# A change to a kernel

A Trainium2 kernel in raw Bass. Each change is traced through the code before it is run; then its result is given, and at the end why.

## The inputs

From the reference program:

~~~python
D_MODEL = 1024
BATCH = 1
SEQ = 256
DEPTH = 2
D_POOL = D_MODEL // 2
POOL_WINDOWS = (2, 4, 8, 16)
N_POOL_GROUPS = len(POOL_WINDOWS)
POOL_GROUP = D_POOL // N_POOL_GROUPS
D_ATTN = D_MODEL // 2
HEAD_DIM = 64
N_HEADS = D_ATTN // HEAD_DIM
DILATED_PATTERNS = ((128, 1), (512, 4), (2048, 16))
Q_BLOCK = 128
D_IN = D_POOL + 3 * D_ATTN
D_FF = 2816
N_EXPERTS = 8
TOP_K = 2
D_FF_EXPERT = 3584
EPS = 1e-6
N_DENSE = (DEPTH + 1) // 2
N_MOE = DEPTH // 2
D_MIX = D_MODEL
N_HEADS_A = 4
N_HEADS_B = 4
N_HEADS_C = D_MIX // HEAD_DIM - N_HEADS_A - N_HEADS_B
ROPE_DIM = HEAD_DIM // 4
ROPE_THETA = 500000.0
MOBA_BLOCK = 256
MOBA_TOPK = 3
DSA_TOPK = 256
IDX_HEADS = 8
IDX_DIM = 64
N_MOD = 9
RMS_EPS = 1e-6
NEG = -1e30
D_IN_2 = sum(SPLIT_SIZES)
_drawn_inputs = setup_inputs
def setup_inputs(seed=0):
    out = dict(first_inputs(seed))
    for name, value in second_inputs(seed + 1).items():
        if name != "x":
            out[name + "_2"] = value
    return out
def setup_inputs(seed=0):
    import zlib
    import numpy as np
    out = dict(_drawn_inputs(seed))
    spreads = {}
    factors = {'b_ada_2': 2.671, 'norm_g_2': 2.771, 'qk_g_2': 8.0, 'out_g_2': 4.263}
    for name, (base, spread) in spreads.items():
        noise = np.random.default_rng([zlib.crc32(name.encode()), seed]).standard_normal(out[name].shape)
        drawn = base * np.exp(spread * noise) if base else spread * noise
        out[name] = __import__('jax').numpy.asarray(drawn.astype(out[name].dtype))
    for name, factor in factors.items():
        out[name] = (out[name] * factor).astype(out[name].dtype)
    return out
~~~

## The kernel

This version passes the check below. Parts that the changes do not touch are left out, as marked.

~~~python
from contextlib import ExitStack
import concourse.bass as bass
import numpy as np
from concourse import mybir
P = 128
T = 256
D = 1024
KB = D // P
TT = T // P
D_FF = 2816
D_FFX = 3584
NE = 8
IDX = 8
NS = 4
TILE = 3072
FB = TILE // KB // P
COLS = FB * P
HD = 64
# ... lines 19 to 21 left out
TAKEN = -3e38
TOPK = min(256, T // 4)
# ... lines 24 to 36 stand in the diff
OUTP = -(-KB // FB)
FF = D_FF // P
FX = D_FFX // P
ADA_PER = 2 * MODB // 4
# ... lines 41 to 43 left out
STREAM = [IN1, OUTP, FF, IN1, OUTP, NE * FX] + [FF, IN2, OUTP, FF] * 2
STARTS = [sum(STREAM[:i]) for i in range(len(STREAM) + 1)]
N_TILES = STARTS[-1]
IN_STAGE = (0, 3, 7, 11)
FFN_STAGE = (2, 5, 6, 9, 10, 13)
MOE_STAGE = 5
# ... lines 50 to 52 left out
CAT_ORDER = (0, 1, 2, 3, 4, 5, 6, 7), (4, 5, 6, 7, 0, 1, 2, 3)
CAT_FIRST = 4, 6
# ... lines 55 to 58 left out
SPLITS = [STARTS[i] - (STREAM[MOE_STAGE] if i > MOE_STAGE else 0) for i in range(len(STREAM) + 1)]
SPLIT_INPUTS = ["n0", "c0", "n1", "n2", "c1", "n5", "n6", "c2", "n7", "n8", "n9", "c3", "n10"]
# ... lines 61 to 78 left out
def build(nc, x_in, wstream, astream, crow, wpool, wrouter, vectors, consts, out):
# ... lines 80 to 83 left out
    AX = mybir.AxisListType.X
    ctx = ExitStack()
    with ctx:
        def sb(name, shape, dtype=fp32):
# ... lines 88 to 95 left out
        cat = hT
        a_parts = sb("a_parts", [P, 2, KB, T], fp32r)
        a_hi, a_lo = a_parts[:, 0], a_parts[:, 1]
        sq = sb("sq", [P, KB, T])
        proj = sb("proj", [P, 21, T])
# ... lines 101 to 103 left out
        vtok = sb("vtok", [P, TT, 1032])
# ... lines 105 to 107 left out
        sm2 = (sm, sq[:, 4:8, :])
        pT = sb("pT", [P, 4, TT, P])
        small = sb("small", [P, 64])
        rope_t = branch[:, 0:4 * T].rearrange("p (i b t) -> p i b t", i=2, b=2)
        cat_sq = branch[:, 0:KB * T].rearrange("p (k t) -> p k t", k=KB)
# ... lines 113 to 128 left out
        zeros = branch[:, 0:D]
# ... lines 130 to 153 left out
        def C(name):
            a, w = CONST[name]
            return cst[:, a:a + w]
        def V(name, i=0, n=None):
            a, w = VEC[name]
            return vec[:, a + i:a + i + (n or 1)]
        ps = ctx.enter_context(nc.psum_tensor("ps", [P, 8, 512], fp32))
        Y = ps[:, 0:4, :].rearrange("p b (h t) -> p (b h) t", h=2)
# ... lines 162 to 165 left out
        split_ready = sem("split_ready")
        split_used = sem("split_used")
        ah_ready = sem("ah_ready")
        as_ready = sem("as_ready")
# ... lines 170 to 174 left out
        consts_loaded = sem("consts_loaded")
# ... lines 176 to 190 left out
        y_done = sem("y_done")
# ... lines 192 to 200 left out
        in_copied = sem("in_copied")
        d_ready = sem("d_ready")
        z_ready = sem("z_ready")
        z_copied = sem("z_copied")
        s_ready = sem("s_ready")
        s_used = sem("s_used")
        max_ready = sem("max_ready")
        exp_ready = sem("exp_ready")
        p_ready = sem("p_ready")
        pt_ready = sem("pt_ready")
        pt_copied = sem("pt_copied")
        o_ready = sem("o_ready")
        o_copied = sem("o_copied")
        csq_ready = sem("csq_ready")
        css_ready = sem("css_ready")
        cat_root = sem("cat_root")
        cat_ready = sem("cat_ready")
# ... lines 218 to 275 left out
        spread_ready = sem("spread_ready")
# ... lines 277 to 293 left out
        def after(engine, name, instruction):
            counts[name] += 1
            instruction.then_inc(chain[name], 1)
            engine.wait_ge(chain[name], counts[name])
# ... lines 298 to 314 left out
        UNITS_BEFORE = [0]
# ... lines 316 to 322 left out
        for tiles in IN_TILES:
            units = []
            for i, (kind, j) in enumerate(tiles):
                n = FB if kind == "f" else TT
# ... lines 327 to 333 stand in the diff
        not_last = {}
        n_ready = 0
# ... lines 336 to 339 left out
        def wait_unit(engine, m, u):
            i, last = unit_tile(m, u)
            if last:
                engine.wait_ge(split_used, i + 1)
# ... lines 344 to 360 left out
        Y_COUNT = {}
        done = 0
        for stage in Y_STAGE:
# ... lines 364 to 397 left out
        def _(pool):
# ... lines 399 to 416 left out
            def ada_rest(g):
                at = g * ADA_PER
                with nc.gpsimd.Fori(1, ADA_PER // ADA_SLOTS) as r:
                    for i in range(ADA_SLOTS):
                        pool.wait_ge(ada_used, r * ADA_SLOTS + (at + i - ADA_SLOTS + 1))
# ... lines 422 to 428 stand in the diff
                for i, step in enumerate((1, 2, 4, 8)):
                    dst = win[i % 2]
# ... lines 431 to 437 left out
                    src = dst
# ... lines 439 to 519 left out
        def _(act):
# ... lines 521 to 592 left out
            def split_input(name, src, ready, before):
                for k in range(KB):
                    act.wait_ge(ready, before + k + 1)
                    nc.scalar.activation(a_hi[:, k, :], src[:, k, :], ACT.Copy).then_inc(ah_ready, 1)
            def hi(stage, i, a, b):
                act.wait_ge(tile_in[(STARTS[stage] + i) % NS], 16 * ((STARTS[stage] + i) // NS + 1))
                q = SPLITS[stage] + i
                nc.scalar.activation(w_hi[:, q % 2, a:b], ring[:, (STARTS[stage] + i) % NS, a:b], ACT.Copy)\
                    .then_inc(hi_ready, 1)
            def hi_tile(stage, i):
                if i < STREAM[stage]:
                    for h in range(2):
                        hi_half(stage, i, h)
            def hi_half(stage, i, h):
# ... lines 607 to 613 stand in the diff
            def in_copies(m, first=0, end=None):
                stage = IN_STAGE[m]
                for n, (i, kind, at, last) in list(enumerate(UNITS[m // 2]))[first:end]:
                    bank = unit_bank(m, n)
                    wait_unit(act, m, n)
                    if kind == "v":
                        cols, (v, tt) = IN_COLS[m // 2], at
                        a, b = sum(cols[:v]), sum(cols[:v + 1])
# ... lines 622 to 632 stand in the diff
                            hi_tile(stage, i + 2)
                        elif m >= 2 and i + 2 == STREAM[stage]:
# ... lines 635 to 637 left out
            def between_units(m, n):
                if n == 7:
                    act.wait_ge(in_copied, UNITS_BEFORE[m] + 8)
# ... lines 641 to 646 left out
                for i in INDEX_JOBS.get(n, ()):
                    nk, at = P * (i // 8 + 1), 16 * (m - 2) + i
                    act.wait_ge(il_ready, at + 1)
                    if at >= 8:
# ... lines 651 to 671 stand in the diff
                            ACT.Copy).then_inc(pt_copied, 1)
# ... lines 673 to 694 stand in the diff
                    inverse_root(proj[:, 14, :], proj[:, 14, :], SS[:, 0:T], V("eps"), 1.0 / 512)\
                        .then_inc(cat_root, 1)
                else:
                    inverse_root(sq[0:16, 0, :], sq[0:16, 0, :], SS[0:16, 0:T], vec[0:16, EPS_AT:EPS_AT + 1])\
                        .then_inc(root_ready, 1)
            def second_root(m):
                act.wait_ge(css_ready, 2 * m + 2)
                if m < 2:
                    inverse_root(proj[:, 15, :], proj[:, 15, :], ps[:, 7, 0:T], V("eps"), 1.0 / 512)\
                        .then_inc(cat_root, 1)
# ... lines 705 to 707 left out
            def cat_hi(m, part):
                for p in part:
                    k = CAT_ORDER[m // 2][p]
                    act.wait_ge(cat_ready, KB * m + p + 1)
                    nc.scalar.activation(a_hi[:, k, :], cat[:, k, :], ACT.Copy).then_inc(ah_ready, 1)
            def cat_norm(m):
# ... lines 714 to 742 stand in the diff
                for h in range(10):
                    n = 8 * (m - 2) + h
# ... lines 745 to 753 left out
                    if h > 1:
# ... lines 755 to 758 left out
                        nc.scalar.activation(st_a[g % 4], st_d[:, g % 2, 1, :], ACT.Exp,
                                             scale=-1.0).then_inc(a_exp, 1)
                        if h % 2 and h >= 5:
                            copy_sticks(m, (h - 2) // 2 - 1)
                def between(i):
                    if i == 0:
                        copy_sticks(m, 3)
                        act.wait_ge(co_copied, 4 * (m - 1))
                        nc.scalar.activation(cat_sq[:, 4:8, :], cat[:, 4:8, :], ACT.Square, scale=HD ** -0.5)\
                            .then_inc(csq_ready, 1)
                    if i in (1, 2):
# ... lines 770 to 776 stand in the diff
                nc.scalar.activation(cat[:, 4 + pair, :], ps[:, 4 + pair % 2, 0:T], ACT.Copy)\
                    .then_inc(co_copied, 1)
            def ffn(f, n):
                base, stage = chunks_before(f), FFN_STAGE[f]
                q0, i0 = SPLITS[stage], STARTS[stage]
# ... lines 782 to 934 left out
        def _(dve):
# ... lines 936 to 963 left out
                def scaled(k):
                    if n < 4:
                        g = V("norm_ffn" if n % 2 else "norm_mix", (n // 2) * KB + k)
                        nc.vector.scalar_tensor_tensor(hT[:, k, :], xT[:, k, :], g, norm_s[:, 1, :],
                                                       ALU.mult, ALU.mult).then_inc(h_ready, 1)
                    else:
                        by = both[:, 2 * KB + k:2 * KB + k + 1] if n == 5 else gs[:, n - 5, k:k + 1]
                        nc.vector.scalar_tensor_tensor(sq[:, k, :], xT[:, k, :], by, norm_s[:, 1, :],
                                                       ALU.mult, ALU.mult).then_inc(normed, 1)
# ... lines 973 to 1005 left out
            def lo(stage, i, a, b, n, free):
                dve.wait_ge(hi_ready, n + 1)
                q = (SPLITS[stage] + i) % 2
                nc.vector.tensor_tensor(w_lo[:, q, a:b], ring[:, (STARTS[stage] + i) % NS, a:b],
                                        w_hi[:, q, a:b], ALU.subtract).then_inc(split_ready, 1)
                if free:
                    dve.wait_ge(split_ready, n + 1)
                    dve.sem_inc(tile_used, 1)
# ... lines 1014 to 1020 stand in the diff
                        head(early, 0)
                        head(early, 1)
                    last, count = Y_COUNT[Y_STAGE[r], k | 1]
                    dve.wait_ge(split_used if last else y_done, count)
                    if gate is None:
                        ins = nc.vector.tensor_tensor(xT[:, k, :], xT[:, k, :], Y[:, k, :], ALU.add)
                    else:
                        ins = nc.vector.scalar_tensor_tensor(xT[:, k, :], Y[:, k, :],
# ... lines 1029 to 1106 stand in the diff
                tiles = STREAM[IN_STAGE[m]]
                def qk_scaled(blocks):
                    for b in blocks:
                        dve.wait_ge(spread_ready, KB * l + b // 2 + 1)
                        nc.vector.scalar_tensor_tensor(proj[:, b, :], proj[:, b, :],
                                                       qkg[:, 4 * l + b // 2:4 * l + b // 2 + 1],
                                                       ps[:, 4 + b // 2 % 2, (b % 2) * T:(b % 2 + 1) * T],
                                                       ALU.mult, ALU.mult).then_inc(qk_ready, 1)
# ... lines 1115 to 1350 left out
                def add(i, half, bank):
                    dve.wait_ge(ys_ready, 2 * i + half + 1)
                    x4 = xT[:, 4 * half:4 * half + 4, :]
                    dve.wait_ge(ys_added, 2 * i + half + 1)
                    nc.vector.tensor_tensor(x4, x4, ps[:, bank:bank + 2, :].rearrange("p b (h t) -> p (b h) t", h=2),
                                            ALU.add).then_inc(ys_added, 1)
# ... lines 1357 to 1520 left out
        def _(pe):
# ... lines 1522 to 1526 left out
            def mm3(o, stationary, moving, start, stop):
                mm(o, stationary[0], moving[0], start=start, stop=False, skip_group_check=True)
                mm(o, stationary[0], moving[1], start=False, stop=False, skip_group_check=True)
                return mm(o, stationary[1], moving[0], start=False, stop=stop, skip_group_check=True)
            def parts(stage, i, a, b):
                q = (SPLITS[stage] + i) % 2
                return w_hi[:, q, a:b], w_lo[:, q, a:b]
            def wait_half(stage, i, k):
                if k % (KB // 2) == 0:
                    pe.wait_ge(split_ready, 2 * (SPLITS[stage] + i) + k // (KB // 2) + 1)
            def wait_input(name, k):
                pe.wait_ge(as_ready, KB * SPLIT_INPUTS.index(name) + k + 1)
# ... lines 1539 to 1561 left out
            def inproj(m, n):
                u = UNITS_BEFORE[m]
                stage = IN_STAGE[m]
                for b in range(FB):
                    if u + b >= 4:
                        pe.wait_ge(in_copied, u + b - 3)
                for k in range(KB):
                    wait_head(n, k)
                    for b in range(FB):
                        at = k * COLS + b * P
                        ins = mm3(ps[:, (u + b) % 4, 0:T], parts(stage, 0, at, at + P),
                                  (a_hi[:, k, :], a_lo[:, k, :]), k == 0, k == KB - 1)
                        if k == KB - 1:
# ... lines 1575 to 1582 stand in the diff
                                wait_half(stage, i, k)
                            if kind == "f":
                                a = k * COLS + b * P
                                ins = mm3(ps[:, bank, 0:T], parts(stage, i, a, a + P),
# ... lines 1587 to 1614 stand in the diff
                    pe.wait_ge(qsq_ready, l + 1)
                    head_sums(qss_ready, sq, range(KB))
                for j in ROPE_JOBS.get(n, ()):
# ... lines 1618 to 1621 left out
                    else:
                        pe.wait_ge(in_copied, UNITS_BEFORE[m] + b + w)
# ... lines 1624 to 1637 left out
                for i in INDEX_JOBS.get(n, ()):
# ... lines 1639 to 1648 left out
                        pe.wait_ge(ir_ready, at - 3)
                    elif 2 <= i < 8:
# ... lines 1651 to 1671 stand in the diff
                                  (a_hi[:, k, :], a_lo[:, k, :]), p == 0 and b % 2 == 0, p == KB - 1)
                        if p == KB - 1:
                            ins.then_inc(split_used if Y_COUNT[stage, b][0] else y_done, 1)
# ... lines 1675 to 1685 left out
            def fill(bank, n):
                for _ in range(n):
                    mm(ps[:, bank, 0:T], ones[:, :], C("cos"), start=True, stop=True)
            def scores(u, tt, qb, kb):
                nk = P * (tt + 1)
                if u:
                    pe.wait_ge(s_used, u)
                for h in range(4):
                    r = (h % 2) * HD
                    ins = mm(ps[:, h % 2, (h // 2) * T:(h // 2) * T + nk],
                             proj[r:r + HD, qb + h // 2, tt * P:(tt + 1) * P],
                             proj[r:r + HD, kb + h // 2, 0:nk], start=True, stop=True)
                ins.then_inc(s_ready, 1)
            def turned(u, tt):
                pe.wait_ge(p_ready, u + 1)
                for i in range(4):
                    for kt in range(tt + 1):
                        at = (i % 2) * T + kt * P
                        ins = nc.tensor.transpose(ps[:, 2 + i // 2, at:at + P],
                                                  sm2[u % 2][:, i, kt * P:(kt + 1) * P], C("ident"))
                ins.then_inc(pt_ready, 1)
            def values(u, tt, v0):
                pe.wait_ge(pt_copied, u + 1)
                if u >= 2:
                    pe.wait_ge(o_copied, u - 1)
# ... lines 1711 to 1750 stand in the diff
                    if part < 2:
                        ins = column_sums(SS[:, 0:T], sq[:, 2 * part:2 * part + 2, :], part == 0, part == 1)
# ... lines 1753 to 1757 left out
                elif part < 2:
                    pe.wait_ge(csq_ready, 3 * m + part + 1)
# ... lines 1760 to 1767 left out
            def cat_spread(m, g):
                l = m - 2
                pe.wait_ge(root_ready, 3 * l + g + 2)
                for p in ((0, 1, 2, 3, 4, 5), (6, 7))[g]:
                    k = CAT_ORDER[1][p]
                    ins = mm(ps[:, (0, 1, 7, 6)[p // 2], (k % 2) * T:(k % 2 + 1) * T],
                             C("spread")[0:16, k * P:(k + 1) * P], sq[0:16, g, :], start=True, stop=True)
                    if p % 2:
# ... lines 1776 to 1783 stand in the diff
                             start=first and i == 0, stop=last and i == len(blocks) - 1,
                             skip_group_check=True)
                if last:
                    ins.then_inc(ready, 1)
            def mixer2(m, n):
                l = m - 2
                inproj(m, n)
                pe.wait_ge(in_copied, UNITS_BEFORE[m + 1])
# ... lines 1792 to 1817 left out
                for h in range(10):
# ... lines 1819 to 1824 left out
                    if h < 8:
# ... lines 1826 to 1832 left out
                        mm(a[:, P:T], ones[:, :], spm[:, T:T + P], start=False, stop=True)
                        mm(a[:, T:T + P], C("after"), spm[:, T:T + P], start=True, stop=True)\
# ... lines 1835 to 1841 stand in the diff
                q0 = SPLITS[stage]
                def up(c, r=0):
                    if c > 1:
                        pe.wait_ge(split_ready, r * 2 + (2 * q0 + up_part(c) + 1))
                    if base + c >= 2:
                        pe.wait_ge(hid_ready, r + (base + c - 1))
                    for k, g in [(k, g) for k in range(KB) for g in range(2)] if c < 2 else \
# ... lines 1849 to 1856 left out
                        hi, lo = parts(stage, c, at, at + P)
# ... lines 1858 to 2078 left out
def _proj_tiles(w):
    f = w.shape[1]
# ... lines 2081 to 2086 stand in the diff
    return np.concatenate([gu.reshape(n, P, 2 * D), wd.reshape(n, P, D)], axis=2)
def _col(v):
# ... lines 2089 to 2092 left out
        at, w = CONST[name]
# ... lines 2094 to 2111 left out
    for tt in range(TT):
# ... lines 2113 to 2134 left out
def kernel(**inputs):
# ... lines 2136 to 2139 left out
    at = 0
    def add(tiles):
        nonlocal at
# ... lines 2143 to 2149 stand in the diff
        else:
            for e in range(NE):
# ... lines 2152 to 2165 left out
    cat_g = np.concatenate([np.concatenate([a["pool_scale"][l], a["attn_gain"][l]]) for l in range(2)])
# ... lines 2167 to 2189 left out
~~~

## The check

Each version is built for the chip and then run in the instruction-level simulator with its race detector on. The run must end, and the outputs must be finite and agree with the reference within bounds. A version can fail by a data race, a semaphore race, a deadlock, NaN or inf, wrong values, a read of memory that it has not written, or a refusal by the build. The simulator fills memory that was never written with NaN and refuses most reads of bytes that still belong to an earlier tile.

## Change 1, to the kernel above

~~~diff
--- before.py
+++ after.py
@@ -24,13 +24,14 @@
 MODB = N_MOD * KB
 CAP = 112
 PAIRS = [(b, min(2, 13 - b)) for b in (8, 10, 12, 0, 2, 4, 6)]
-IN1_F, IN1_V = 4, (384, 128)
+IN1_F, IN1_V = 4, (256, 256)
 IN2_F, IN2_V = 7, (384, 384, 264)
 IN1 = IN1_F + len(IN1_V)
 IN2 = IN2_F + len(IN2_V)
 IN_TILES = ([("f", i) for i in range(IN1_F)] + [("v", i) for i in range(len(IN1_V))],
             [("f", i) for i in range(5)] + [("v", 0), ("f", 5), ("f", 6), ("v", 1), ("v", 2)])
 IN_COLS = IN1_V, IN2_V
+QKV_DST = (4, 5, 8, 9, None, None, None, None, 6, 7, 10, 11)
 INDEX_JOBS = {18: (0, 1), 19: (2, 3), 20: (4, 5), 21: (6, 7), 22: (8, 9, 10, 11), 23: (12, 13, 14, 15)}
 ROPE_JOBS = {11: (0, 1), 14: (2,), 16: (3,), 17: (4,), 18: (5,), 19: (6,)}
 SPREAD_JOBS = {12: (0, 1), 15: (2, 3)}
@@ -327,7 +328,20 @@
                 units += [(i, kind, FB * j + b if kind == "f" else (j, b), b == n - 1) for b in range(n)]
             UNITS.append(units)
         def unit_bank(m, n):
-            return n - 10 if m < 2 and n >= IN1_F * FB else (UNITS_BEFORE[m] + n) % 4
+            if m < 2:
+                return n if n < 4 else 4 + n % 2
+            return (UNITS_BEFORE[m] + n) % 4
+        def bank_free(m, n):
+            if m < 2 and n >= 4:
+                return UNITS_BEFORE[m] + n - 1
+            return max(UNITS_BEFORE[m] + n - 3, 1)
+        def tile_half(stage, i, h):
+            w = 2 * D if stage in IN_STAGE[:2] and i >= IN1_F else TILE
+            return h * w // 2, (h + 1) * w // 2
+        def turned_p(u, i, kt):
+            if u % 2 == 0:
+                return pT[:, i, u % 4 // 2, :]
+            return proj[:, i if u % 4 == 1 else (4, 5, 8, 9)[i], kt * P:(kt + 1) * P]
         def unit_tile(m, u):
             i, _, _, last = UNITS[m // 2][u]
             return SPLITS[IN_STAGE[m]] + i, last
@@ -422,7 +436,7 @@
                         pool.dma_start(ada_w[:, i, :], astream[bass.ds(r * ADA_SLOTS + (at + i), 1), :, :]
                                        .rearrange("a p n -> p (a n)")).then_inc(ada_in[i], 16)
             def windows(m):
-                pool.wait_ge(in_copied, UNITS_BEFORE[m] + 4)
+                pool.wait_ge(in_copied, UNITS_BEFORE[m] + 8)
                 if m == 0:
                     pool.wait_ge(consts_loaded, 16 * 3)
                 src = upad
@@ -607,7 +621,7 @@
                 q = SPLITS[stage] + i
                 if q >= 2:
                     act.wait_ge(split_used, q - 1)
-                hi(stage, i, h * TILE // 2, (h + 1) * TILE // 2)
+                hi(stage, i, *tile_half(stage, i, h))
             def hi_outproj(stage):
                 for i in range(2, OUTP):
                     hi_tile(stage, i)
@@ -622,11 +636,12 @@
                         nc.scalar.activation(vtok[:, tt, a:b], ps[:, bank, 0:b - a], ACT.Copy)\
                             .then_inc(in_copied, 1)
                     else:
-                        if m < 2 and at < 4:
-                            dst, scale = upad[:, at, 16:16 + T], 1.0
+                        if m < 2 and 4 <= at < 8:
+                            dst, scale = upad[:, at - 4, 16:16 + T], 1.0
                         else:
-                            isq = (4 <= at < 8) if m < 2 else (13 <= at < 17)
-                            dst, scale = proj[:, at, :], (HD ** -0.5 if isq else 1.0)
+                            isq = at in (0, 1, 8, 9) if m < 2 else (13 <= at < 17)
+                            dst = proj[:, QKV_DST[at] if m < 2 else at, :]
+                            scale = HD ** -0.5 if isq else 1.0
                         nc.scalar.activation(dst, ps[:, bank, 0:T], ACT.Copy, scale=scale).then_inc(in_copied, 1)
                     if last:
                         if i + 2 < STREAM[stage]:
@@ -651,21 +666,28 @@
                         act.wait_ge(ir_used, at - 7)
                     nc.scalar.activation(relu_l[:, i % 8, 0:nk], ps[:, index_bank(i), 0:nk], ACT.Relu)\
                         .then_inc(ir_ready, 1)
-            def softmax_units(m, block0, between):
+            def exps(u):
+                nk, at = P * (u % 2 + 1), 16 * (u % 2)
+                act.wait_ge(max_ready, u + 1)
+                for h in range(4):
+                    nc.scalar.activation(sm2[u % 2][:, h, 0:nk], sm2[u % 2][:, h, 0:nk], ACT.Exp,
+                                         bias=small[:, at + h:at + h + 1],
+                                         accum_out=small[:, at + 4 + h:at + 5 + h]).then_inc(exp_ready, 1)
+            def copy_out(u, b):
+                tt = u % 2
+                act.wait_ge(o_ready, u + 1)
+                nc.scalar.activation(
+                    cat[:, b:b + 2, tt * P:(tt + 1) * P],
+                    ps[:, 4 + u % 2, 0:T].rearrange("p (b t) -> p b t", b=2), ACT.Copy)\
+                    .then_inc(o_copied, 1)
+            def softmax_units(m, between):
                 for i in range(5):
                     if i < 4:
-                        u, nk = 4 * m + i, P * (i % 2 + 1)
-                        act.wait_ge(max_ready, u + 1)
-                        at = 16 * (u % 2)
-                        for h in range(4):
-                            nc.scalar.activation(sm2[u % 2][:, h, 0:nk], sm2[u % 2][:, h, 0:nk], ACT.Exp,
-                                                 bias=small[:, at + h:at + h + 1],
-                                                 accum_out=small[:, at + 4 + h:at + 5 + h]).then_inc(exp_ready, 1)
+                        exps(4 * m + i)
                     if i > 0:
                         u, tt = 4 * m + i - 1, (i - 1) % 2
                         act.wait_ge(pt_ready, u + 1)
-                        if u:
-                            act.wait_ge(o_ready, u)
+                        act.wait_ge(o_ready, u)
                         nc.scalar.activation(
                             pT[:, :, 0:tt + 1, :],
                             ps[:, 2:4, :].rearrange("p b (h k t) -> p (b h) k t", h=2, k=TT)[:, :, 0:tt + 1, :],
@@ -673,22 +695,36 @@
                         if i == 3:
                             first_root(m)
                         between(i)
-                        act.wait_ge(o_ready, u + 1)
-                        b = block0 + 2 * ((i - 1) // 2)
-                        nc.scalar.activation(
-                            cat[:, b:b + 2, tt * P:(tt + 1) * P],
-                            ps[:, 4 + u % 2, 0:T].rearrange("p (b t) -> p b t", b=2), ACT.Copy)\
-                            .then_inc(o_copied, 1)
+                        b = 2 * ((i - 1) // 2)
+                        copy_out(u, b)
                         if tt == 1:
                             act.wait_ge(o_copied, u + 1)
-                            if m < 2:
-                                squares, scale = (proj[:, 12:14, :] if b == 4 else sq[:, 0:2, :]), 1.0
-                            else:
-                                squares, scale = cat_sq[:, b:b + 2, :], HD ** -0.5
-                            nc.scalar.activation(squares, cat[:, b:b + 2, :], ACT.Square, scale=scale)\
-                                .then_inc(csq_ready, 1)
+                            nc.scalar.activation(cat_sq[:, b:b + 2, :], cat[:, b:b + 2, :], ACT.Square,
+                                                 scale=HD ** -0.5).then_inc(csq_ready, 1)
                     else:
                         between(0)
+            def copy_turned(u):
+                act.wait_ge(pt_ready, u + 1)
+                if u % 2 == 0:
+                    dst = pT[:, :, u % 4 // 2, :]
+                    src = ps[:, 2:4, :].rearrange("p b (h k t) -> p (b h) k t", h=2, k=TT)[:, :, 0, :]
+                else:
+                    dst = proj[:, 0:4, :].rearrange("p (a b) t -> p a b t", a=2) if u % 4 == 1 else \
+                        proj[:, 4:12, :].rearrange("p (a b) t -> p a b t", a=2)[:, :, 0:2, :]
+                    src = ps[:, 2:4, :].rearrange("p a (b t) -> p a b t", b=2)
+                nc.scalar.activation(dst, src, ACT.Copy).then_inc(pt_copied, 1)
+            def pair_squares(m, b):
+                act.wait_ge(o_copied, 4 * m + b - 2)
+                nc.scalar.activation(proj[:, 12:14, :] if b == 4 else sq[:, 0:2, :], cat[:, b:b + 2, :],
+                                     ACT.Square).then_inc(csq_ready, 1)
+            def pooled(m):
+                for j in range(2):
+                    act.wait_ge(z_ready, 2 * m + j + 1)
+                    nc.scalar.activation(cat[:, 2 * j:2 * j + 2, :],
+                                         ps[:, 6 + j, :].rearrange("p (b t) -> p b t", b=2),
+                                         ACT.Copy).then_inc(z_copied, 1)
+                act.wait_ge(z_copied, 2 * (m + 1))
+                nc.scalar.activation(sq[:, 0:4, :], cat[:, 0:4, :], ACT.Square).then_inc(csq_ready, 1)
             def first_root(m):
                 act.wait_ge(css_ready, 2 * m + 1)
                 if m < 2:
@@ -714,29 +750,40 @@
                 cat_hi(m, range(4, CAT_FIRST[m // 2]))
                 second_root(m)
                 cat_hi(m, range(CAT_FIRST[m // 2], KB))
-                if m < 2:
-                    hi_half(IN_STAGE[m] + 1, 1, 1)
                 hi_outproj(IN_STAGE[m] + 1)
             def mixer1(m):
+                u, out = 4 * m, IN_STAGE[m] + 1
                 if m:
                     act.wait_ge(zero_rows, 16 * NE)
-                in_copies(m, end=14)
-                def between(i):
-                    if i == 0:
-                        in_copies(m, first=14)
-                        for j in range(2):
-                            act.wait_ge(z_ready, 2 * m + j + 1)
-                            nc.scalar.activation(cat[:, 2 * j:2 * j + 2, :],
-                                                 ps[:, 6 + j, :].rearrange("p (b t) -> p b t", b=2),
-                                                 ACT.Copy).then_inc(z_copied, 1)
-                    if i == 1:
-                        act.wait_ge(z_copied, 2 * (m + 1))
-                        nc.scalar.activation(sq[:, 0:4, :], cat[:, 0:4, :], ACT.Square).then_inc(csq_ready, 1)
-                    if i in (1, 2, 3):
-                        hi_half(IN_STAGE[m] + 1, (i - 1) // 2, (i - 1) % 2)
-                    if i == 4:
-                        cat_hi(m, range(4))
-                softmax_units(m, 4, between)
+                in_copies(m, 0, 5)
+                exps(u)
+                in_copies(m, 5, 6)
+                exps(u + 1)
+                in_copies(m, 6, 8)
+                copy_turned(u)
+                in_copies(m, 8, 10)
+                copy_turned(u + 1)
+                in_copies(m, 10, 13)
+                pooled(m)
+                exps(u + 2)
+                in_copies(m, 13, 14)
+                hi_half(out, 0, 0)
+                first_root(m)
+                hi_half(out, 0, 1)
+                exps(u + 3)
+                in_copies(m, 14, 15)
+                copy_turned(u + 2)
+                cat_hi(m, range(4))
+                in_copies(m, 15, 16)
+                hi_half(out, 1, 0)
+                copy_out(u, 4)
+                copy_out(u + 1, 4)
+                pair_squares(m, 4)
+                copy_turned(u + 3)
+                copy_out(u + 2, 6)
+                hi_half(out, 1, 1)
+                copy_out(u + 3, 6)
+                pair_squares(m, 6)
                 cat_norm(m)
             def mixer2(m):
                 in_copies(m)
@@ -770,7 +817,7 @@
                         hi_half(IN_STAGE[m] + 1, 1, i - 1)
                     if i == 4:
                         cat_hi(m, range(4))
-                softmax_units(m, 0, between)
+                softmax_units(m, between)
                 cat_norm(m)
             def copy_sticks(m, pair):
                 act.wait_ge(co_ready, 8 * (m - 2) + 2 * pair + 2)
@@ -1014,7 +1061,7 @@
             def lo_tiles(stage, tiles):
                 for i in tiles:
                     for h in range(2):
-                        lo(stage, i, h * TILE // 2, (h + 1) * TILE // 2, 2 * (SPLITS[stage] + i) + h, h == 1)
+                        lo(stage, i, *tile_half(stage, i, h), 2 * (SPLITS[stage] + i) + h, h == 1)
             def residual(r, gate=None, early=None):
                 for k in range(KB):
                     if early and k == 6:
@@ -1029,78 +1076,91 @@
                                                              hg[:, gate, k:k + 1], xT[:, k, :],
                                                              ALU.mult, ALU.add)
                     ins.then_inc(x_ready, 1)
-            def softmax_units(m, masks, meanwhile=None):
+            def masked(u, mask):
+                nk, buf, at = P * (u % 2 + 1), sm2[u % 2], 16 * (u % 2)
+                s_ps = ps[:, 0:2, :].rearrange("p b (h t) -> p (b h) t", h=2)[:, :, 0:nk]
+                dve.wait_ge(s_ready, u + 1)
+                if u >= 2:
+                    dve.wait_ge(pt_ready, u - 1)
+                nc.vector.tensor_tensor(buf[:, :, 0:nk], s_ps, mask.unsqueeze(1).broadcast_to([P, 4, nk]), ALU.add)\
+                    .then_inc(s_used, 1)
+                dve.wait_ge(s_used, u + 1)
+                nc.vector.tensor_reduce(small[:, at:at + 4], buf[:, :, 0:nk], AX, ALU.max, negate=True)\
+                    .then_inc(max_ready, 1)
+            def divided(u):
+                nk, buf, at = P * (u % 2 + 1), sm2[u % 2], 16 * (u % 2)
+                dve.wait_ge(exp_ready, 4 * (u + 1))
+                after(dve, "dve", nc.vector.reciprocal(small[:, at + 8:at + 12], small[:, at + 4:at + 8]))
+                nc.vector.tensor_tensor(buf[:, :, 0:nk], buf[:, :, 0:nk],
+                                        small[:, at + 8:at + 12].unsqueeze(2).broadcast_to([P, 4, nk]), ALU.mult)\
+                    .then_inc(p_ready, 1)
+            def softmax_units(m, masks, meanwhile):
                 for i in range(5):
                     if i < 4:
-                        u, nk, buf = 4 * m + i, P * (i % 2 + 1), sm2[i % 2]
-                        s_ps = ps[:, 0:2, :].rearrange("p b (h t) -> p (b h) t", h=2)[:, :, 0:nk]
-                        dve.wait_ge(s_ready, u + 1)
-                        if u >= 2:
-                            dve.wait_ge(pt_ready, u - 1)
-                        nc.vector.tensor_tensor(buf[:, :, 0:nk], s_ps,
-                                                masks[i].unsqueeze(1).broadcast_to([P, 4, nk]), ALU.add)\
-                            .then_inc(s_used, 1)
-                        dve.wait_ge(s_used, u + 1)
-                        at = 16 * (u % 2)
-                        nc.vector.tensor_reduce(small[:, at:at + 4], buf[:, :, 0:nk], AX, ALU.max, negate=True)\
-                            .then_inc(max_ready, 1)
+                        masked(4 * m + i, masks[i])
                     if i > 0:
-                        u = 4 * m + i - 1
-                        at = 16 * (u % 2)
-                        dve.wait_ge(exp_ready, 4 * (u + 1))
-                        after(dve, "dve", nc.vector.reciprocal(small[:, at + 8:at + 12], small[:, at + 4:at + 8]))
-                        nk, buf = P * ((i - 1) % 2 + 1), sm2[(i - 1) % 2]
-                        nc.vector.tensor_tensor(
-                            buf[:, :, 0:nk], buf[:, :, 0:nk],
-                            small[:, at + 8:at + 12].unsqueeze(2).broadcast_to([P, 4, nk]), ALU.mult)\
-                            .then_inc(p_ready, 1)
-                        if meanwhile and i < 4:
+                        divided(4 * m + i - 1)
+                        if i < 4:
                             meanwhile(i - 1)
+            def cat_scaled(m, p):
+                k = CAT_ORDER[m // 2][p]
+                if m < 2:
+                    g, by = V("cat_g", m * KB + k), proj[:, 14 + k // 4, :]
+                else:
+                    g = V("out_g", (m - 2) * KB + k)
+                    by = ps[:, (0, 1, 7, 6)[p // 2], (k % 2) * T:(k % 2 + 1) * T]
+                    dve.wait_ge(spread_ready, KB * (m - 2) + KB // 2 + p // 2 + 1)
+                nc.vector.scalar_tensor_tensor(cat[:, k, :], cat[:, k, :], g, by,
+                                               ALU.mult, ALU.mult).then_inc(cat_ready, 1)
+            def cat_rest(m, p):
+                k = CAT_ORDER[m // 2][p]
+                dve.wait_ge(ah_ready, KB * SPLIT_INPUTS.index(f"c{m}") + p + 1)
+                dve.wait_ge(cat_ready, KB * m + p + 1)
+                nc.vector.tensor_tensor(a_lo[:, k, :], cat[:, k, :], a_hi[:, k, :],
+                                        ALU.subtract).then_inc(as_ready, 1)
             def cat_norm(m):
                 first = CAT_FIRST[m // 2]
-                e = SPLIT_INPUTS.index(f"c{m}")
-                def scaled(p):
-                    k = CAT_ORDER[m // 2][p]
-                    if m < 2:
-                        g, by = V("cat_g", m * KB + k), proj[:, 14 + k // 4, :]
-                    else:
-                        g = V("out_g", (m - 2) * KB + k)
-                        by = ps[:, (0, 1, 7, 6)[p // 2], (k % 2) * T:(k % 2 + 1) * T]
-                        dve.wait_ge(spread_ready, KB * (m - 2) + KB // 2 + p // 2 + 1)
-                    nc.vector.scalar_tensor_tensor(cat[:, k, :], cat[:, k, :], g, by,
-                                                   ALU.mult, ALU.mult).then_inc(cat_ready, 1)
-                def rest(p):
-                    k = CAT_ORDER[m // 2][p]
-                    dve.wait_ge(ah_ready, KB * e + p + 1)
-                    dve.wait_ge(cat_ready, KB * m + p + 1)
-                    nc.vector.tensor_tensor(a_lo[:, k, :], cat[:, k, :], a_hi[:, k, :],
-                                            ALU.subtract).then_inc(as_ready, 1)
-                if m < 2:
-                    dve.wait_ge(cat_root, 2 * m + 1)
-                for p in range(first):
-                    scaled(p)
-                if m < 2:
-                    lo_outproj(m, 1, 0)
-                for p in range(first):
-                    rest(p)
-                if m < 2:
+                if m >= 2:
+                    for p in range(first):
+                        cat_scaled(m, p)
+                    for p in range(first):
+                        cat_rest(m, p)
+                else:
                     dve.wait_ge(cat_root, 2 * m + 2)
-                scaled(first)
+                cat_scaled(m, first)
                 for p in range(first + 1, KB):
-                    scaled(p)
-                    rest(p - 1)
-                rest(KB - 1)
-                if m < 2:
-                    lo_outproj(m, 1, 1)
+                    cat_scaled(m, p)
+                    cat_rest(m, p - 1)
+                cat_rest(m, KB - 1)
                 lo_tiles(IN_STAGE[m] + 1, range(2, OUTP))
             def lo_outproj(m, j, h):
                 stage = IN_STAGE[m] + 1
                 lo(stage, j, h * TILE // 2, (h + 1) * TILE // 2, 2 * (SPLITS[stage] + j) + h, h == 1)
             def mixer1(m):
-                lo_tiles(IN_STAGE[m], range(2, STREAM[IN_STAGE[m]]))
+                u, stage = 4 * m, IN_STAGE[m]
+                first = CAT_FIRST[0]
+                masks = [C(f"lmult{i}") for i in range(2)]
+                lo_tiles(stage, [2])
                 dve.wait_ge(consts_loaded, 16 * 3)
-                softmax_units(m, [C(f"lmult{i % 2}") for i in range(4)],
-                              lambda i: lo_outproj(m, 0, i - 1) if i else None)
+                masked(u, masks[0])
+                divided(u)
+                masked(u + 1, masks[1])
+                lo_tiles(stage, [3])
+                divided(u + 1)
+                lo_tiles(stage, [4, 5])
+                masked(u + 2, masks[0])
+                divided(u + 2)
+                masked(u + 3, masks[1])
+                lo_outproj(m, 0, 0)
+                dve.wait_ge(cat_root, 2 * m + 1)
+                for p in range(first):
+                    cat_scaled(m, p)
+                lo_outproj(m, 0, 1)
+                divided(u + 3)
+                for p in range(first):
+                    cat_rest(m, p)
+                for h in range(2):
+                    lo_outproj(m, 1, h)
                 cat_norm(m)
             def mixer2(m):
                 l = m - 2
@@ -1575,8 +1635,8 @@
                             ins.then_inc(split_used if b == FB - 1 else in_ready, 1)
                 for n, (i, kind, at, last) in enumerate(UNITS[m // 2]):
                     if i:
-                        u, bank = UNITS_BEFORE[m] + n, unit_bank(m, n)
-                        pe.wait_ge(in_copied, UNITS_BEFORE[m] + min(n - 1, 12) if m < 2 and kind == "v" else max(u - 3, 1))
+                        bank = unit_bank(m, n)
+                        pe.wait_ge(in_copied, bank_free(m, n))
                         b = (at - FB * (at // FB)) if kind == "f" else at[1]
                         for k in range(KB):
                             if b == 0:
@@ -1587,28 +1647,44 @@
                                           (a_hi[:, k, :], a_lo[:, k, :]), k == 0, k == KB - 1)
                             else:
                                 cols = IN_COLS[m // 2][at[0]]
+                                step = cols if m < 2 else COLS
                                 tokens = slice(b * P, (b + 1) * P)
                                 ins = mm3(ps[:, bank, 0:cols], (a_hi[:, k, tokens], a_lo[:, k, tokens]),
-                                          parts(stage, i, k * COLS, k * COLS + cols), k == 0, k == KB - 1)
+                                          parts(stage, i, k * step, k * step + cols), k == 0, k == KB - 1)
                         ins.then_inc(split_used if last else in_ready, 1)
                     if m >= 2:
                         between_units(m, n)
-                    elif n >= 12:
-                        early_scores(m, n)
-            def early_scores(m, n):
+                    else:
+                        between_units1(m, n)
+            def between_units1(m, n):
+                u = 4 * m
+                if n == 4:
+                    pe.wait_ge(consts_loaded, 16 * 3)
+                    pe.wait_ge(in_copied, UNITS_BEFORE[m] + 4)
+                    scores(u, 0, 4, 8)
+                if n == 5:
+                    scores(u + 1, 1, 4, 8)
+                if n == 7:
+                    turned(u, 0)
+                if n == 9:
+                    pe.wait_ge(pt_copied, u + 1)
+                    turned(u + 1, 1)
                 if n == 12:
-                    pe.wait_ge(consts_loaded, 16 * 3)
-                    pe.wait_ge(in_copied, UNITS_BEFORE[m] + 12)
-                    scores(4 * m, 0, 4, 8)
-                if n == 13:
-                    scores(4 * m + 1, 1, 4, 8)
-                if n == 14:
                     pe.wait_ge(d_ready, m + 1)
                     for g in range(4):
                         ins = mm(ps[:, 6 + g // 2, (g % 2) * T:(g % 2 + 1) * T], wp[:, 4 * m + g, :],
                                  sq[:, g, :], start=True, stop=True)
                         if g % 2:
                             ins.then_inc(z_ready, 1)
+                    pe.wait_ge(in_copied, UNITS_BEFORE[m] + 12)
+                    scores(u + 2, 0, 6, 10)
+                if n == 13:
+                    scores(u + 3, 1, 6, 10)
+                    sums(m, 0)
+                    sums(m, 1)
+                if n == 14:
+                    pe.wait_ge(pt_copied, u + 2)
+                    turned(u + 2, 0)
             def between_units(m, n):
                 l = m - 2
                 if n == 8:
@@ -1651,21 +1727,55 @@
                         pe.wait_ge(ir_ready, at - 1)
                     mm(ps[:, index_bank(i), 0:P * (tt + 1)], proj[r:r + HD, 8 + j // 2, tt * P:(tt + 1) * P],
                        proj[r:r + HD, 12, 0:P * (tt + 1)], start=True, stop=True).then_inc(il_ready, 1)
+            def outproj1(m):
+                stage, u = IN_STAGE[m] + 1, 4 * m
+                def blocks(i, p):
+                    k = CAT_ORDER[0][p]
+                    wait_input(f"c{m}", p)
+                    pe.wait_ge(split_ready, 2 * (SPLITS[stage] + i) + k // (KB // 2) + 1)
+                    for b in range(i * FB, i * FB + FB):
+                        at = k * COLS + (b - i * FB) * P
+                        ins = mm3(Y[:, b, :], parts(stage, i, at, at + P),
+                                  (a_hi[:, k, :], a_lo[:, k, :]), p == 0 and b % 2 == 0, p == KB - 1)
+                        if p == KB - 1:
+                            ins.then_inc(split_used if Y_COUNT[stage, b][0] else y_done, 1)
+                pe.wait_ge(in_copied, UNITS_BEFORE[m] + 15)
+                values(u, 0, 0)
+                pe.wait_ge(in_copied, UNITS_BEFORE[m] + 16)
+                values(u + 1, 1, 0)
+                pe.wait_ge(pt_copied, u + 3)
+                turned(u + 3, 1)
+                values(u + 2, 0, 256)
+                pe.wait_ge(s_used, u + 4)
+                blocks(0, 0)
+                blocks(0, 1)
+                values(u + 3, 1, 256)
+                sums(m, 2)
+                blocks(0, 2)
+                blocks(0, 3)
+                sums(m, 3)
+                for p in range(CAT_FIRST[0]):
+                    blocks(1, p)
+                for i in range(2):
+                    for p in range(CAT_FIRST[0], KB):
+                        blocks(i, p)
+                for b in range(2 * FB, KB):
+                    for k in range(KB):
+                        if b == 2 * FB:
+                            wait_half(stage, 2, k)
+                        at = k * COLS + (b - 2 * FB) * P
+                        ins = mm3(Y[:, b, :], parts(stage, 2, at, at + P),
+                                  (a_hi[:, k, :], a_lo[:, k, :]), k == 0, k == KB - 1)
+                    ins.then_inc(split_used if Y_COUNT[stage, b][0] else y_done, 1)
             def outproj(m):
                 stage = IN_STAGE[m] + 1
-                if m >= 2:
-                    pe.wait_ge(cat_ready, KB * m + CAT_FIRST[1])
-                    pe.wait_ge(split_ready, 2 * SPLITS[stage] + 2)
-                for p, k in enumerate(CAT_ORDER[m // 2]):
-                    if m >= 2 and p == CAT_FIRST[1]:
+                pe.wait_ge(cat_ready, KB * m + CAT_FIRST[1])
+                pe.wait_ge(split_ready, 2 * SPLITS[stage] + 2)
+                for p, k in enumerate(CAT_ORDER[1]):
+                    if p == CAT_FIRST[1]:
                         cat_spread(m, 1)
-                    if m < 2 and p == 0:
-                        fill(3, 3)
-                    if m >= 2 and p == CAT_FIRST[1]:
                         fill(3, 2)
                     wait_input(f"c{m}", p)
-                    if m < 2:
-                        wait_half(stage, 0, k)
                     for b in range(FB):
                         at = k * COLS + b * P
                         ins = mm3(Y[:, b, :], parts(stage, 0, at, at + P),
@@ -1711,40 +1821,36 @@
                 for h in range(4):
                     r = (h % 2) * HD
                     for kt in range(tt + 1):
+                        i = 2 * (h % 2) + h // 2
                         ins = mm(ps[r:r + HD, 4 + u % 2, (h // 2) * P:(h // 2 + 1) * P],
-                                 vtok[:, kt, v0 + h * HD:v0 + (h + 1) * HD], pT[:, 2 * (h % 2) + h // 2, kt, :],
+                                 vtok[:, kt, v0 + h * HD:v0 + (h + 1) * HD],
+                                 turned_p(u, i, kt) if u < 8 else pT[:, i, kt, :],
                                  start=kt == 0, stop=kt == tt)
                 ins.then_inc(o_ready, 1)
-            def attend(m, q0, k0):
-                step = 4 if m >= 2 else 2
-                for u in range(-1 if m >= 2 else 0, 4):
+            def attend(m):
+                for u in range(-1, 4):
                     if u < 2:
                         v = u + 2
-                        scores(4 * m + v, v % 2, q0 + step * (v // 2), k0 + step * (v // 2))
-                        if m >= 2 and u < 1:
+                        scores(4 * m + v, v % 2, 4 * (v // 2), 2 + 4 * (v // 2))
+                        if u < 1:
                             if u < 0:
                                 pe.wait_ge(co_copied, 4 * (m - 2) + 3)
                             fill(4, 2)
                     if u >= 0:
-                        if m >= 2 and u == 0:
+                        if u == 0:
                             pe.wait_ge(arg_ready, 8 * (m - 1))
                             pe.wait_ge(co_copied, 4 * (m - 1))
-                        if u == 2 and m < 2:
-                            pe.wait_ge(o_copied, 4 * m + 1)
-                            fill(4, 1)
                         turned(4 * m + u, u % 2)
                         if u:
                             sums(m, u - 1)
                         if u == 0:
-                            if m < 2:
-                                pe.wait_ge(in_copied, UNITS_BEFORE[m + 1])
                             fill(4, 1)
                         if u >= 2:
                             pe.wait_ge(o_copied, 4 * m + u - 1)
-                            fill(4 + u % 2, 1 if m < 2 and u == 2 else 2)
-                        if m >= 2 and u == 3:
+                            fill(4 + u % 2, 2)
+                        if u == 3:
                             cat_spread(m, 0)
-                        values(4 * m + u, u % 2, (IDX if m >= 2 else 0) + 256 * (u // 2))
+                        values(4 * m + u, u % 2, IDX + 256 * (u // 2))
             def sums(m, part):
                 if m < 2:
                     pe.wait_ge(csq_ready, 3 * m + max(part, 1))
@@ -1776,8 +1882,7 @@
                         ins.then_inc(spread_ready, 1)
             def mixer1(m, n):
                 inproj(m, n)
-                attend(m, 4, 8)
-                outproj(m)
+                outproj1(m)
             def head_sums(ready, squares, blocks, first=True, last=True, at=0):
                 for i, b in enumerate(blocks):
                     ins = mm(SS[0:16, at:at + T], C("headsel")[:, b * 16:(b + 1) * 16], squares[:, b, :],
@@ -1835,7 +1940,7 @@
                             .then_inc(af_ready, 1)
                     if h > 1:
                         weigh(h - 2)
-                attend(m, 0, 2)
+                attend(m)
                 outproj(m)
             def ffn(f, n, norm_n):
                 base, stage = chunks_before(f), FFN_STAGE[f]
@@ -2081,6 +2186,10 @@
     n = -(-f // COLS)
     w = np.pad(w, ((0, 0), (0, n * COLS - f)))
     return w.reshape(KB, P, n, COLS).transpose(2, 1, 0, 3).reshape(n, P, TILE)
+def _value_tiles(w):
+    n = w.shape[1] // 256
+    t = w.reshape(KB, P, n, 256).transpose(2, 1, 0, 3).reshape(n, P, 2 * D)
+    return np.concatenate([t, np.zeros((n, P, TILE - 2 * D), np.float32)], axis=2)
 def _ffn_tiles(wg, wu, wd):
     n = wg.shape[1] // P
     gu = np.stack([w.reshape(KB, P, n, P).transpose(2, 1, 0, 3) for w in (wg, wu)], axis=3)
@@ -2143,7 +2252,9 @@
         stream[at:at + len(tiles)] = tiles
         at += len(tiles)
     for l in range(2):
-        add(_proj_tiles(a["w_in"][l]))
+        u, q, k, v = np.split(a["w_in"][l], 4, axis=1)
+        add(_proj_tiles(np.concatenate([q[:, :256], k[:, :256], u, q[:, 256:], k[:, 256:]], axis=1)))
+        add(_value_tiles(v))
         add(_proj_tiles(a["w_out"][l]))
         if l == 0:
             add(_ffn_tiles(a["ffn_wg"][0], a["ffn_wu"][0], a["ffn_wd"][0]))
~~~

### Trace

1. Hunks in order.
- Constants: IN1_V becomes (256, 256); QKV_DST is added.
- Helpers: `unit_bank` (PSUM banks 0-3, then 4/5), `bank_free`, `tile_half`, and `turned_p` (pT or proj).
- Pool: `windows` waits in_copied +8.
- ACT: `hi_half` takes its range from `tile_half`; `in_copies` gets new destinations.
- ACT: `exps`, `copy_out`, `copy_turned`, `pair_squares` and `pooled` are split out; `mixer1` is rewritten; a `hi_half` leaves `cat_norm`.
- DVE: `masked`, `divided`, `cat_scaled` and `cat_rest` are split out; `mixer1` is rewritten.
- PE: `inproj` waits `bank_free` and steps v tiles by 256; `between_units1` and `outproj1` are new; `attend` and `outproj` serve only m >= 2.
- Host: w_in columns are reordered; `_value_tiles` is added.

2. Column order against destinations. FB = 3072/8/128 = 3, so tiles 0-3 carry blocks 0-11 and there are 16 units. The host writes q 0,1; k 0,1; u 0-3; q 2,3; k 2,3. QKV_DST sends blocks 0,1 to proj 4,5; 2,3 to 8,9; 8,9 to 6,7; 10,11 to 10,11. Blocks 4-7 go to `upad[:, at - 4, ...]`, and the q scale applies to `at in (0, 1, 8, 9)`. `windows` reads upad after 8 copies, which are units 0-7. The mapping agrees.

3. Value tiles. `reshape(KB, P, n, 256).transpose(2, 1, 0, 3)` gives k*256 + column, and PE reads `k * step` with step 256. `tile_half` yields 0:1024 and 1024:2048; k = 0..3 ends at 1024, matching `wait_half`. The zero pad of 1024 makes 3072. Bytes of w_hi and w_lo past 2048 are not read for these tiles. No fault here.

4. Are banks 4/5 reused before they are copied? Unit n >= 4 waits in_copied UB+n-1, so unit n-2, from n = 6 on the same bank's previous owner, is copied. Unit 6 waits for units 0-4. `scores(u)` into banks 0/1 waits UB+4, which covers units 0-3. `values(u)` into bank 4 waits UB+15 (unit 14), and `values(u+1)` into bank 5 waits UB+16. Who used banks 4/5 just before each mixer is in left-out lines.

5. Turned probabilities. For u%4 == 1, `copy_turned` writes proj 0-3; for 3 it writes proj 4,5,8,9. `turned_p` reads the same blocks with i = 2a+b. Overwriting proj 4,5,8,9 follows `pt_ready >= u+4`; scores u and u+1 were issued earlier on PE, whose matmuls complete in program order by the Trainium skill's TensorE page. Banks 2/3 are guarded by pt_copied before each `turned`, and `values(u+3)` waits pt_copied u+4 before `blocks(1, 0)` touches bank 2.

6. Accumulation bits in `blocks`. b=2 starts at p=0 and clears bank 1; b=3 starts later with start False onto cleared bits in its own columns, so its first write overwrites. b=4 clears bank 2 before b=5. In bank 3, b=7's start clears b=6's bits, but b=6 is complete and its data stay (the Trainium skill's PSUM page: bits, not data, are cleared). Blocks finish in order 0..7, so the order of the Y_COUNT increments holds.

7. Deadlock, for m=0, u=0.
- PE after n=5 waits s_used 1; DVE `masked(0)` needs lo tile 2, whose hi follows unit 2.
- PE at n=7 needs unit 5 copied; ACT passes `exps(0)` first, which needs masked(0) only.
- PE at n=12 needs unit 10; ACT passes copy_turned(1) (pt_ready 2 from n=9).
- `pooled` needs z_ready 2 from n=12.
- n=13's scores(3) needs masked(2): s_ready 3 and pt_ready 1.
- n=15 needs unit 13 copied, after exps(2).
- In `outproj1`, UB+16 needs ACT past copy_turned(2) and `cat_hi`, which needs DVE's cat_scaled after first_root; css_ready comes from n=13.

Every wait is met by earlier work, so no cycle appears.

8. Are the in-projection operands still live when ACT reuses them? ACT's order near the end is `in_copies(m, 14, 15)`, `copy_turned(u + 2)`, `cat_hi(m, range(4))`, and only then `in_copies(m, 15, 16)`. `cat_hi` does `nc.scalar.activation(a_hi[:, k, :], cat[:, k, :], ACT.Copy)` for k = 0..3. On PE, unit 15 (second token half of value tile 1) reads `a_hi[:, k, tokens]` and `a_lo[:, k, tokens]` for k = 0..7, tokens 128:256. `a_hi` is the single view `a_parts[:, 0]`, with no second copy. The write and the read therefore overlap in a_hi[:, 0:4, 128:256].

9. Does any wait put unit 15 before that write? Facts for ACT:
- Copying unit 14 waits its own in_ready; unit 14 is not last in its tile.
- `copy_turned(u + 2)` waits pt_ready u+3, incremented by `turned(u + 2)` in `between_units1(m, 14)`. PE issues that before unit 15.
- `cat_hi` waits cat_ready KB*m+p+1. DVE's `cat_scaled` for p 0..3 follows masked(u+3) (s_ready from n=13), lo_outproj(0,0) and cat_root 2m+1 from `first_root`, whose css_ready comes from sums at n=13.
- `hi_half(out, 0, *)` waits split_used q-1, which is tile 4, ended by unit 13.

None of these depends on unit 15. In the removed code, `between(0)` ran `in_copies(m, first=14)`, covering unit 15, before `cat_hi` at i == 4; that order is gone.

10. Does the opposite order exist, with unit 15 after cat_hi? PE before unit 15 waits in_copied UB+14 and the split halves of tile 5, all earlier than cat_hi. So neither order is imposed. Both become eligible right after turned(u+2), and ACT may overwrite a_hi[:, 0:4] while PE still reads it. This is an unordered read and write of SBUF in both m = 0 and m = 1.

11. The same for a_lo: `cat_rest` p 0..3 waits ah_ready and cat_ready, then writes `a_lo[:, k, :]`. DVE has also waited exp_ready for u+3, which ACT supplies before unit 14's copy. Again nothing names unit 15, so this is a second unordered pair.

12. Remaining places. `sq[:, 0:2]` is rewritten by `pair_squares(m, 6)` after first_root, hence after sums 0 has read it. The `small` slots are reused two units later, after `divided` of the earlier unit. copy_out into cat 4-7 aliases hT, whose splitting ended before the first unit was copied. No further fault shows.

13. Weighing: layout, banks and wait cycles hold. The missing order between unit 15's reads of a_hi/a_lo and the early cat_hi/cat_rest writes exists on every schedule, because no semaphore chain joins them. Wrong sums could follow from it, but a race detector should report the access pair first. The forecast is a data race on a_hi.

Verdict before the run: it fails with a data race (chance of passing: 6 in 100).

### Result

The version failed with a data race.

~~~text
RaceCondition: Single-core race (core 0)
WRITE(a_parts) without proper synchronization with prior op READ(a_parts) which is PE instruction #437, but this WRITE is only synchronized with PE instructions through #435.
Prior Instruction I-13085 :  PE Matmult out=[dt.float32@ps_set+2560:[[4096, 128], [1, 256]]] in=[dt.float32r@w_parts_set+9216:[[12288, 128], [1, 256]], dt.float32r@a_parts_set+128:[[4096, 128], [1, 128]]] start_tensor_calc=False stop_tensor_calc=False tile_size=(128, 128) tile_position=(0, 0) 
Current Instruction I-728 : ACT Activation wait:S[cat_ready]>=1 out=[dt.float32r@a_parts_set:[[4096, 128], [1, 256]]] in=[dt.float32@hT_set:[[2048, 128], [1, 256]], 0, 1, 0] func=ActivationFunctionType.Copy  update:S[ah_ready]++1
~~~

## Trying a fix

Steps 8 and 9 found it. The READ, PE #437, is unit 15: bank 5 (`ps_set+2560`), a_hi k = 0, tokens from 128. The WRITE, I-728, is `cat_hi` for k = 0, ordered only through #435. Copying unit 15 first supplies the order, for step 11's a_lo too, through `ah_ready`.

~~~diff
--- before.py
+++ after.py
@@ -774,6 +774,6 @@
                 in_copies(m, 14, 15)
                 copy_turned(u + 2)
+                in_copies(m, 15, 16)
                 cat_hi(m, range(4))
-                in_copies(m, 15, 16)
                 hi_half(out, 1, 0)
                 copy_out(u, 4)
~~~

`in_copies(m, 15, 16)` waits `split_used` for tile 5, raised by unit 15's last matmul, so every a_hi and a_lo read precedes `cat_hi`, and `cat_rest` follows through `ah_ready`. No count changes. Unit 15 needs only `in_copied` UB+14, tile 5's split and `turned(u + 2)`, all supplied earlier, so no cycle arises. The remaining risk is a second fault behind the first, in bank or buffer sharing with left-out lines. Chance of passing: 77 in 100.

The patched version passed the check.

The run confirms that the moved line orders the reported accesses; the patched version was not run on a chip. The patch cures the fault: `cat_hi` now comes after the wait for unit 15's last matmul. It gives up the overlap of `cat_hi(m, range(4))` with unit 15, and keeps the rest of the change. The run does not show that the `a_lo` pair would have been reported by itself. The printed code shows no other place to mend.

## Why change 1 failed

The rule comes from the message: a write must be ordered after earlier reads of the same bytes. Before the change, `between(0)` ran `in_copies(m, first=14)`, with the wait for unit 15, ahead of `cat_hi` at `i == 4`. The new `mixer1` lost that order.

A chip could be harmed too. The Trainium skill's architecture page says engines run in parallel and unsynchronised access to one memory is a real hazard. No run on a chip tested whether the sums come out wrong.

The trace in hindsight. One clause of step 5 is false: `turned(u, 0)` at `n == 7` has no `pt_copied` wait before it. Banks 2 and 3 are free there because the `in_copied` wait for UB+4 at `n == 4` covers units 2 and 3, so the conclusion of the step stands. Steps 8 to 10 hold and decided the case.

Step 11's second pair, on `a_lo`, is not in the message, and no run tested it alone.

The pass supports the conclusions of steps 2 to 7 and 12 in the simulator: layout, accumulation bits and the absence of a wait cycle. Step 4 left the earlier owner of banks 4 and 5 to left-out lines.

To carry over. When an engine's work is reordered so that a buffer is refilled earlier, check that the refill still follows the completion of the last matmul that reads the old contents, through its own semaphore, a later matmul's, an explicit drain's, or a chain of waits. A wait that only an earlier instruction on the same PE queue satisfies is not enough.
